# A change to a kernel

A Trainium2 kernel in Tile for eight cores. Each change is traced through the code before it is run; then its result is given, and at the end why.

## The inputs

From the reference program:

~~~python
D_MODEL = 1024
BATCH = 1
SEQ = 1024
DEPTH = 1
DEC_BATCH = 1
DEC_SEQ = 256
PAST_LEN = 128
GRID_W = 64
WIN_H = 8
WIN_W = 16
NA_HEADS = 8
NA_HEAD_DIM = 64
D_NA = NA_HEADS * NA_HEAD_DIM
RWKV_HEADS = 8
RWKV_HEAD_DIM = 64
D_RWKV = RWKV_HEADS * RWKV_HEAD_DIM
DECAY_LORA = 64
ICLR_LORA = 64
GATE_LORA = 128
N_DIR = 2
D_FF = 4 * D_MODEL
N_BRANCH = 2
D_SHIFT = 3 * D_RWKV + N_DIR * DECAY_LORA + N_DIR * ICLR_LORA + GATE_LORA
D_IN = 3 * D_NA + D_SHIFT + N_BRANCH * D_MODEL
RMS_EPS = 1e-6
GN_EPS = 64e-5
kernel_name = 'hybrid_natten_rwkv7_encoder'
_drawn_inputs = setup_float32
def setup_float32(seed: int = 0) -> dict:
    key = jax.random.key(0)
    ks = jax.random.split(key, 32)
    f32 = jnp.float32
    def nrm(k, shape, scale):
        return jax.random.normal(k, shape, f32) * scale
    return {
        'x_prompt': nrm(ks[0], (BATCH, SEQ, D_MODEL), 1.0),
        'x_sample': nrm(ks[1], (DEC_BATCH, DEC_SEQ, D_MODEL), 1.0),
        'w_in': nrm(ks[2], (DEPTH, D_MODEL, D_IN), D_MODEL ** -0.5),
        'b_gate': nrm(ks[3], (DEPTH, N_BRANCH * D_MODEL), 0.1),
        'rpb': nrm(ks[4], (DEPTH, NA_HEADS, 2 * WIN_H - 1, 2 * WIN_W - 1), 0.1),
        'mu_prev': jax.random.uniform(ks[5], (DEPTH, D_SHIFT), f32, 0.0, 0.5),
        'mu_next': jax.random.uniform(ks[6], (DEPTH, D_SHIFT), f32, 0.0, 0.5),
        'w0': jax.random.uniform(ks[7], (DEPTH, N_DIR, D_RWKV), f32, -6.0, -0.5),
        'w2': nrm(ks[8], (DEPTH, N_DIR, DECAY_LORA, D_RWKV), 0.1),
        'a0': nrm(ks[9], (DEPTH, N_DIR, D_RWKV), 0.1),
        'a2': nrm(ks[10], (DEPTH, N_DIR, ICLR_LORA, D_RWKV), 0.1),
        'g2': nrm(ks[11], (DEPTH, GATE_LORA, D_RWKV), GATE_LORA ** -0.5),
        'k_k': 0.85 + nrm(ks[12], (DEPTH, D_RWKV), 0.02),
        'k_a': 1.0 + nrm(ks[13], (DEPTH, D_RWKV), 0.02),
        'r_k': nrm(ks[14], (DEPTH, RWKV_HEADS, RWKV_HEAD_DIM), 0.1),
        'ln_w': 1.0 + nrm(ks[15], (DEPTH, D_RWKV), 0.02),
        'ln_b': nrm(ks[16], (DEPTH, D_RWKV), 0.02),
        'w_proj_a': nrm(ks[17], (DEPTH, D_NA, D_MODEL), D_NA ** -0.5),
        'w_proj_b': nrm(ks[18], (DEPTH, D_RWKV, D_MODEL), D_RWKV ** -0.5),
        'w_out': nrm(ks[19], (DEPTH, D_MODEL, D_MODEL), D_MODEL ** -0.5),
        'w_up': nrm(ks[20], (DEPTH, D_MODEL, D_FF), D_MODEL ** -0.5),
        'w_down': nrm(ks[21], (DEPTH, D_FF, D_MODEL), D_FF ** -0.5),
        'norm_pre_mix': 1.0 + nrm(ks[22], (DEPTH, D_MODEL), 0.02),
        'norm_post_mix': 1.0 + nrm(ks[23], (DEPTH, D_MODEL), 0.02),
        'norm_pre_ffn': 1.0 + nrm(ks[24], (DEPTH, D_MODEL), 0.02),
        'norm_post_ffn': 1.0 + nrm(ks[25], (DEPTH, D_MODEL), 0.02),
    }
def setup_float32(seed=0):
    import zlib
    import numpy as np
    out = dict(_drawn_inputs(seed))
    spreads = {}
    factors = {'k_k': 10.674,
     'k_a': 3.349,
     'ln_w': 11.079,
     'ln_b': 12.224,
     'norm_post_mix': 10.631,
     'norm_pre_ffn': 39.087,
     'norm_post_ffn': 58.468,
     'rpb': 6.24}
    for name, (base, spread) in spreads.items():
        noise = np.random.default_rng([zlib.crc32(name.encode()), seed]).standard_normal(out[name].shape)
        drawn = base * np.exp(spread * noise) if base else spread * noise
        out[name] = __import__('jax').numpy.asarray(drawn.astype(out[name].dtype))
    for name, factor in factors.items():
        out[name] = (out[name] * factor).astype(out[name].dtype)
    return out
def setup_inputs():
    return {k: jnp.asarray(v).astype(jnp.bfloat16) for k, v in setup_float32(0).items()}
~~~

## The kernel

This version passes the check below. Parts that the changes do not touch are left out, as marked.

~~~python
import math
from concourse import mybir
import concourse.bass as bass
from concourse.replica_groups import get_cc_xor_peer_info
F32 = mybir.dt.float32
BF = mybir.dt.bfloat16
AF = mybir.ActivationFunctionType
ALU = mybir.AluOpType
AX = mybir.AxisListType
G8 = [list(range(8))]
ENG = mybir.EngineType
EIGHT = ("core_a", "core_b", "hbm")
KAP = 0.5 * math.exp(-0.5)
EPS = 1e-6
GN_EPS = 64e-5
NEG = -1e30
def input_shard_spec():
    return {
        "rpb": (None, EIGHT, None, None),
        "w0": (None, None, EIGHT),
        "w2": (None, None, None, EIGHT),
        "a0": (None, None, EIGHT),
# ... lines 23 to 30 left out
def kernel(tc, ins, outs):
    nc = tc.nc
    V, S, P, T, SP = nc.vector, nc.scalar, nc.gpsimd, nc.tensor, nc.sync
    pid = nc.partition_id()
    w_in = ins["w_in"][0]
    with tc.sbuf_pool(name="keep", bufs=1) as kp, \
# ... lines 37 to 39 left out
            tc.tile_pool(name="dr", bufs=1, space=bass.MemoryType.DRAM) as dr:
        def pa(shape, dt=F32):
            return psA.tile(shape, dt, name="pa", tag="pa")
        def pn(shape, dt=F32):
            return psN.tile(shape, dt, name="pn", tag="pn")
        def pr(shape, dt=F32):
            return psR.tile(shape, dt, name="pr", tag="pr")
        w_upa = kp.tile([128, 8, 2048], BF, name="w_upa")
        w_out = kp.tile([128, 8, 1024], BF, name="w_out")
        wpa = kp.tile([128, 4, 1024], BF, name="wpa")
        wpb = kp.tile([128, 4, 1024], BF, name="wpb")
        ident = kp.tile([128, 128], BF, name="ident")
        ones = kp.tile([128, 128], BF, name="ones")
        prm = kp.tile([128, 64], F32, name="prm")
        gvecf = prm[:, 0:32].rearrange("p (a k) -> p a k", a=4)
        gates = kp.tile([128, 8, 2, 160], BF, name="gates")
        tpa = kp.tile([128, 8, 160], BF, name="tpa")
        xoT = kp.tile([128, 8, 160], BF, name="xoT")
        rxA = kp.tile([128, 4, 160], BF, name="rxA")
        rxB = kp.tile([128, 4, 160], BF, name="rxB")
        cst = kp.tile([128, 4], F32, name="cst")
        pwk = kp.tile([128, 2], F32, name="pwk")
        V.memset(pwk[:], -0.5)
        with tc.sbuf_pool(name="mix", bufs=1) as mp, tc.sbuf_pool(name="mix2", bufs=2) as mp2:
            sqk = mp.tile([128, 1280], BF, name="sqk")
            nkk = mp.tile([128, 1280], BF, name="nkk")
            ta = mp.tile([128, 1280], BF, name="ta")
            bb = mp.tile([128, 1280], BF, name="bb")
            kd = mp.tile([128, 1280], BF, name="kd")
            sg = mp.tile([128, 10, 128], BF, name="sg")
            E13 = mp.tile([128, 2560], BF, name="E13")
            E1, E3 = E13[:, 0:1280], E13[:, 1280:2560]
            E2 = mp.tile([128, 1280], BF, name="E2")
            sst = mp.tile([128, 10], F32, name="sst")
            pc = mp.tile([128, 20], F32, name="pc")
            hoc = mp.tile([128, 8, 160], BF, name="hoc")
            kS = mp.tile([128, 1280], BF, name="kS")
            rS = mp.tile([128, 1280], BF, name="rS")
            qv = mp.tile([128, 1280], BF, name="qv")
            kv = mp.tile([128, 1284], BF, name="kv")
            AR = mp.tile([128, 20, 2, 64], BF, name="AR")
            Bt = mp.tile([128, 20, 64], BF, name="Bt")
            Kt = mp.tile([128, 20, 64], BF, name="Kt")
            G1 = mp.tile([128, 20, 3, 64], BF, name="G1")
            L0 = [mp.tile([128, 4, 64], BF, name="L0_%d" % g) for g in range(5)]
            T0 = [mp.tile([128, 4, 64], BF, name="T0_%d" % g) for g in range(5)]
            D = [slice(0, 64), slice(64, 128)]
            TT, Lc = {}, {}
            def bc(ap, n):
                return ap.unsqueeze(1).broadcast_to([128, n] + list(ap.shape[1:]))
            def gsl(g):
                return slice(4 * g, 4 * g + 4)
            def cl(g):
                return [(j, 4 * g + j) for j in range(4)]
            with tc.sbuf_pool(name="early", bufs=1) as ep, tc.sbuf_pool(name="early2", bufs=2) as ep2:
                xop = ep.tile([128, 1024], BF, name="xop")
                xos = ep.tile([36, 1024], BF, name="xos")
                wlo = ep.tile([128, 8, 384], BF, name="wlo")
                prow = ep.tile([48, 128], BF, name="prow")
                prow2 = ep.tile([16, 128], BF, name="prow2")
                V.memset(cst[:, 0:1], EPS)
                S.activation(cst[:, 3:4], cst[:, 0:1], AF.Tanh)
                P.memset(ones[:], 1.0)
                P.affine_select(out=ident[:], in_=ones[:], pattern=[[-1, 128]], compare_op=ALU.is_equal, fill=0.0,
                                base=0, channel_multiplier=1)
                mkh = ep.tile([36, 8], F32, name="mkh")
# ... lines 106 to 117 left out
                wh = ep.tile([128, 3, 8, 128], BF, name="wh")
                halves = [(1536, 2048), (512, 2560), (0, 1024)]
                def load_wh(m):
                    for h, b in enumerate(halves[m]):
                        SP.dma_start(out=wh[:, m, :, 64 * h:64 * h + 64],
                                     in_=w_in[:, bass.ds(pid * 64 + b, 64)].rearrange("(k p) n -> p k n", p=128))
# ... lines 124 to 133 left out
                for i, nm in enumerate(("mu_prev", "mu_next")):
                    src = ins[nm][0][0:1536].rearrange("(a c) -> a c", a=3)[:, bass.ds(pid * 64, 64)]
                    P.dma_start(out=p2v[7 + 3 * i:10 + 3 * i], in_=src.unsqueeze(1).broadcast_to([3, 2, 64]))
                def prow2_rest():
                    P.dma_start(out=prow2[6:7, :], in_=ins["a0"][0].flatten().unsqueeze(0))
                    for i, ap in enumerate((ins["k_k"][0:1, :], ins["k_a"][0:1, :], ins["r_k"][0])):
                        P.dma_start(out=p2v[13 + i:14 + i], in_=ap.unsqueeze(1).broadcast_to([1, 2, 64]))
                w0r = mp.tile([1, 128], BF, name="w0r")
                SP.dma_start(out=w0r[:], in_=ins["w0"][0].flatten().unsqueeze(0))
                w2bd = mp.tile([128, 128], BF, name="w2bd")
                a2bd = mp.tile([128, 128], BF, name="a2bd")
                g2s = mp.tile([128, 64], BF, name="g2s")
                V.memset(w2bd[:], 0.0)
                V.memset(a2bd[:], 0.0)
                for d in range(2):
                    SP.dma_start(out=a2bd[64 * d:64 * d + 64, 64 * d:64 * d + 64], in_=ins["a2"][0, d])
                    SP.dma_start(out=w2bd[64 * d:64 * d + 64, 64 * d:64 * d + 64], in_=ins["w2"][0, d])
                padr = ep.tile([64, 15, 128], BF, name="padr")
                V.memset(padr[:], 0.0)
                SP.dma_start(out=padr[:, :, 48:79], in_=ins["rpb"][0, 0].partition_broadcast(64))
                scr = dr.tile([64, 15 * 128], BF, name="scr")
                SP.dma_start(out=scr[:], in_=padr[:].rearrange("p a b -> p (a b)"))
                Bq = mp.tile([128, 15, 64], BF, name="Bq")
# ... lines 157 to 160 left out
                lnw = mp.tile([128, 64], BF, name="lnw")
                lnb = mp.tile([128, 64], BF, name="lnb")
# ... lines 163 to 168 left out
                def sel(out, in_, n, base, cm, step, op, fill):
                    P.affine_select(out=out, in_=in_, pattern=[[step, n]], compare_op=op, fill=fill, base=base,
                                    channel_multiplier=cm)
                zro = w_out[:, 0, 0:512]
                V.memset(zro[:], 0.0)
                bgh = mp.tile([128, 16], F32, name="bgh")
                hTp = ep.tile([128, 8, 8, 128], BF, name="hTp")
                hTs = ep.tile([128, 8, 8, 32], BF, name="hTs")
                elp = mp.tile([128, 3, 8, 128], BF, name="elp")
                els = mp.tile([128, 3, 8, 32], BF, name="els")
                oss = ep.tile([128, 2], F32, name="oss")
                V.memset(oss[:], 1.0)
                dgo = ep.tile([128, 164], BF, name="dgo")
                pw = mp.tile([128, 16], F32, name="pw")
                V.memset(pw[:], -0.5)
                PIECES = [(0, 512, 1, range(0, 4)), (512, 512, 513, range(4, 8)), (1024, 256, 1026, range(8, 10))]
                ho = ep.tile([128, 8, 164], BF, name="ho")
                msr = tc.manual_schedule(engines={ENG.PE, ENG.Activation, ENG.DVE, ENG.Pool})
                msr.__enter__()
                def warm(n):
                    ps = pn([128, 512])
                    for _ in range(n):
                        T.matmul(ps[:], lhsT=zro[:, 0:128], rhs=zro[:], start=True, stop=True)
# ... lines 192 to 198 left out
                tri = mp.tile([128, 4, 128], BF, name="tri")
                P.memset(tri[:], 0.0)
                for q in range(2):
                    ps_ = slice(64 * q, 64 * q + 64)
                    o1 = ones[ps_, 0:64]
                    sel(tri[ps_, 0, ps_], o1, 64, 0, -1, 1, ALU.is_ge, 0.0)
                    sel(tri[ps_, 1, ps_], o1, 64, 0, -1, 1, ALU.is_gt, 0.0)
# ... lines 206 to 219 left out
                for k0 in (0, 2, 4, 6):
# ... lines 221 to 225 left out
                    if k0 % 4 == 0:
                        V.tensor_tensor(out=ho[:, k0:k0 + 2, :], in0=ps[:],
                                        in1=gvecf[:, 0, k0:k0 + 2].unsqueeze(2).broadcast_to([128, 2, 164]), op=ALU.mult)
                    else:
                        for q in range(2):
# ... lines 231 to 244 left out
                csh = mp.tile([128, 6], F32, name="csh")
                def cshift(o, ab):
                    V.tensor_tensor(out=csh[:, o:o + 3], in0=ab[0], in1=ab[1], op=ALU.add)
                    V.tensor_scalar(out=csh[:, o:o + 3], in0=csh[:, o:o + 3], scalar1=-1.0, scalar2=1.0, op0=ALU.mult, op1=ALU.add)
# ... lines 249 to 254 left out
                lsh = ep.tile([128, 3, 162], F32, name="lsh")
# ... lines 256 to 262 left out
                mlp = ep.tile([128, 3, 128], BF, name="mlp")
                mls = ep.tile([128, 3, 32], BF, name="mls")
# ... lines 265 to 284 left out
                elsf = els[:].rearrange("p m r t -> p m (r t)")
                def lora(m, t0, n):
                    return elpf[:, m, t0:t0 + n] if t0 < 1024 else elsf[:, m, t0 - 1024:t0 - 1024 + n]
                for k0, n in ((0, 3), (3, 3), (6, 2)):
# ... lines 289 to 302 left out
                rk_b = mp.tile([128, 1], BF, name="rk_b")
                V.tensor_copy(out=rk_b[:], in_=prm[:, 63:64])
                cshift(0, mu_h)
                mrk = mp.tile([128, 3], F32, name="mrk")
# ... lines 307 to 309 left out
                cq = mp.tile([128, 4], F32, name="cq")
# ... lines 311 to 313 left out
                id2 = mp.tile([128, 64], BF, name="id2")
                nid2 = mp.tile([128, 64], BF, name="nid2")
                cen = mp.tile([128, 64], BF, name="cen")
                D3 = ep.tile([128, 3, 128], BF, name="D3")
                DV = mp.tile([128, 3, 128], BF, name="DV")
# ... lines 319 to 327 left out
                mk = mp.tile([128, 2, 64], F32, name="mk")
                mkl = mp.tile([128, 64], F32, name="mkl")
                def consts():
                    V.tensor_scalar(out=mk[0:64, 0, :], in0=tri[0:64, 1, 0:64], scalar1=-1.0, scalar2=None, op0=ALU.mult)
                    V.tensor_scalar(out=mk[64:128, 0, :], in0=tri[64:128, 3, 64:128], scalar1=-1.0, scalar2=None, op0=ALU.mult)
                    V.tensor_copy(out=mk[0:64, 1, :], in_=tri[0:64, 0, 0:64])
                    V.tensor_copy(out=mk[64:128, 1, :], in_=tri[64:128, 2, 64:128])
                    V.tensor_scalar(out=mkl[0:64, :], in0=tri[0:64, 3, 0:64], scalar1=-1.0, scalar2=None, op0=ALU.mult)
                    V.tensor_scalar(out=mkl[64:128, :], in0=tri[64:128, 1, 64:128], scalar1=-1.0, scalar2=None, op0=ALU.mult)
                rkr = ep.tile([128, 1284], BF, name="rkr")
# ... lines 338 to 340 left out
                SEGS = [[(0, 511, 1)], [(511, 512, 512)], [(1023, 1, 1024), (1024, 256, 1026)]]
                H0, H1 = slice(0, 64), slice(64, 128)
                def hT_(k, t0, n):
                    return hTp[:, k].rearrange("p r t -> p (r t)")[:, t0:t0 + n] if t0 < 1024 else hTs[:, k].rearrange("p r t -> p (r t)")[:, 0:n]
                hps = [pa([128, 512]), pa([128, 512]), pn([128, 512])]
                def hp_mm(ps, m, pi_, k0, k1):
                    t0, n, hc, tl = PIECES[pi_]
                    for k in range(k0, k1):
                        T.matmul(ps[:, 0:n], lhsT=wh[:, m, k, :], rhs=hT_(k, t0, n), start=(k == 0), stop=(k == 7))
                def head_proj(m, pi_):
                    t0, n, hc, tl = PIECES[pi_]
                    if m == 0:
                        ps = hps[pi_]
# ... lines 354 to 362 left out
                shp = {}
                def sh_mm(p):
                    pk_, pr_ = pr([128, 512]), pr([128, 512])
                    a_ = SEGS[p][0][0]
                    for t0, n, hc in SEGS[p]:
                        for i, o in enumerate((0, -1, 1)):
                            for h, ps in ((H1, pk_), (H0, pr_)):
                                T.matmul(ps[:, t0 - a_:t0 - a_ + n], lhsT=D3[h, i, :], rhs=rkr[h, hc + o:hc + o + n],
                                         start=(i == 0), stop=(i == 2))
                    shp[p] = (a_, SEGS[p][-1][0] + SEGS[p][-1][1], pk_, pr_)
                def sh_ev(p):
                    a_, b_, pk_, pr_ = shp[p]
                    S.copy(kS[:, a_:b_], pk_[:, 0:b_ - a_])
                    V.tensor_copy(out=rS[:, a_:b_], in_=pr_[:, 0:b_ - a_])
                def sqk_(p):
                    a_, b_ = shp[p][0:2]
                    S.activation(sqk[0:64, a_:b_], kS[0:64, a_:b_], AF.Square, scale=kk_c[0:64, :])
                def hp_steps():
                    for m in (1, 2):
                        for p in range(3):
                            t0, n, hc, tl = PIECES[p]
                            ps = pa([128, 512])
                            for k in range(0, 8, 2):
                                hp_mm(ps, m, p, k, k + 2)
                                if k == 6 and m == 1:
                                    S.copy(kv[:, hc:hc + n], ps[:, 0:n])
                                elif k == 6:
                                    S.activation(qv[:, t0:t0 + n], ps[:, 0:n], AF.Copy, scale=cst[:, 2:3])
                                yield
                hst = hp_steps()
                def gate_steps(ms):
                    for m in ms:
                        ps = pr([128, 160])
                        for k in range(8):
                            T.matmul(ps[:], lhsT=w_upa[:, k, 128 * m:128 * m + 128], rhs=hoc[:, k, :], start=(k == 0), stop=(k == 7))
                            if k % 4 == 3:
                                if k == 7:
                                    S.activation(gates[:, m % 8, m // 8, :], ps[:], AF.Tanh, bias=bgh[:, m:m + 1], scale=0.5)
                                yield
                def hs(n=1):
                    for _ in range(n):
                        next(hst, None)
                def gate_m(m):
                    ps = pa([128, 160])
                    for k in range(8):
                        T.matmul(ps[:], lhsT=w_upa[:, k, 128 * m:128 * m + 128], rhs=hoc[:, k, :],
                                 start=(k == 0), stop=(k == 7))
                    S.activation(gates[:, m % 8, m // 8, :], ps[:], AF.Tanh, bias=bgh[:, m:m + 1], scale=0.5)
                def gate_half(b):
                    V.tensor_scalar(out=gates[:, :, b, :], in0=gates[:, :, b, :], scalar1=0.5, scalar2=0.5, op0=ALU.mult, op1=ALU.add)
                def gate_fin(b):
                    for j in (2 * b, 2 * b + 1):
                        P.tensor_copy(out=w_upa[:, 0, 512 * j:512 * j + 1], in_=rxB[:, 0, 0:1] if b else rxA[:, 0, 0:1])
                        SP.dma_start(out=w_upa[:, :, 512 * j:512 * j + 512], in_=wupv[:, :, 512 * j:512 * j + 512])
                def prod(p):
                    a, b = ((0, 8), (8, 16), (16, 20))[p]
                    c3 = lambda t, a, b: t[:, 64 * a:64 * b].rearrange("p (c s) -> p c s", s=64)
                    V.tensor_tensor(out=AR[:, a:b, 0, :], in0=c3(nkk, a, b), in1=c3(E2, a, b), op=ALU.mult)
                    V.tensor_tensor(out=Bt[:, a:b, :], in0=c3(bb, a, b), in1=c3(E3, a, b), op=ALU.mult)
                    V.tensor_tensor(out=AR[:, a:b, 1, :], in0=c3(rS, a, b), in1=c3(E1, a, b), op=ALU.mult)
                    V.tensor_tensor(out=Kt[:, a:b, :], in0=c3(kd, a, b), in1=c3(E3, a, b), op=ALU.mult)
                def kk_a(p):
                    t0, n, hc, tl = PIECES[p]
                    c_ = slice(tl[0], tl[0] + len(tl))
                    pss = pn([128, 10])
                    for i in tl:
                        T.matmul(pss[:, i:i + 1], lhsT=sqk[0:64, 128 * i:128 * i + 128], rhs=ones[0:64, 0:1], start=True, stop=True)
                    V.tensor_scalar(out=sst[:, c_], in0=pss[:, c_], scalar1=1e-12, scalar2=None, op0=ALU.add)
                    P.tensor_tensor(out=sst[:, c_], in0=sst[:, c_], in1=pw[:, c_], op=ALU.pow)
                def kk_b(p):
                    t0, n, hc, tl = PIECES[p]
                    ps = pn([128, 512])
                    for j, i in enumerate(tl):
                        dg = ep2.tile([128, 128], BF, name="dgk", tag="dgk")
                        V.tensor_scalar(out=dg[:], in0=ident[:], scalar1=sst[:, i:i + 1], scalar2=None, op0=ALU.mult)
                        T.matmul(ps[:, 128 * j:128 * j + 128], lhsT=ones[:], rhs=dg[:], start=True, stop=True)
                    V.scalar_tensor_tensor(out=nkk[:, t0:t0 + n], in0=kS[:, t0:t0 + n], scalar=kk_c, in1=ps[:, 0:n],
                                           op0=ALU.mult, op1=ALU.mult)
                def iclr(p):
                    t0, n, hc, tl = PIECES[p]
                    ps = pr([128, 512])
                    T.matmul(ps[:, 0:n], lhsT=a2bd[:], rhs=lora(1, t0, n), start=True, stop=True)
                    S.activation(ta[:, t0:t0 + n], ps[:, 0:n], AF.Tanh, bias=cq[:, 0:1], scale=0.5)
                    P.tensor_scalar(out=kd[:, t0:t0 + n], in0=ta[:, t0:t0 + n], scalar1=cq[:, 1:2], scalar2=cq[:, 2:3], op0=ALU.mult, op1=ALU.add)
                    S.activation(bb[:, t0:t0 + n], ta[:, t0:t0 + n], AF.Copy, bias=0.5, scale=0.5)
                def kb(p):
                    t0, n, hc, tl = PIECES[p]
                    sl = slice(t0, t0 + n)
                    V.tensor_tensor(out=kd[:, sl], in0=kd[:, sl], in1=kS[:, sl], op=ALU.mult)
                    V.tensor_tensor(out=bb[:, sl], in0=bb[:, sl], in1=nkk[:, sl], op=ALU.mult)
                def decay(p):
                    t0, n, hc, tl = PIECES[p]
                    ps = pr([128, 512])
                    for j, i in enumerate(tl):
                        cs = slice(128 * j, 128 * j + 128)
                        T.matmul(ps[:, cs], lhsT=lora(0, 128 * i, 128), rhs=w2bd[:], start=True, stop=False)
                        T.matmul(ps[:, cs], lhsT=ones[0:1, :], rhs=w0r[:], start=False, stop=True)
                    th = ep2.tile([128, 512], F32, name="th", tag="th")
                    S.activation(th[:, 0:n], ps[:, 0:n], AF.Tanh, scale=0.5)
                    sgv = sg[:, tl[0]:tl[0] + len(tl), :].rearrange("p a b -> p (a b)")
                    V.tensor_scalar(out=sgv, in0=th[:, 0:n], scalar1=1.0, scalar2=None, op0=ALU.add)
                def tri_mm(p):
                    t0, n, hc, tl = PIECES[p]
                    pi = pr([128, 512])
                    pe = pr([128, 512])
                    for j, i in enumerate(tl):
                        cs = slice(128 * j, 128 * j + 128)
                        for d in range(2):
                            hs = slice(64 * d, 64 * d + 64)
                            T.matmul(pi[hs, cs], lhsT=sg[:, i, hs], rhs=tri[:, 2 * d, :], start=True, stop=True)
                            T.matmul(pe[hs, cs], lhsT=sg[:, i, hs], rhs=tri[:, 2 * d + 1, :], start=True, stop=True)
                    sl = slice(t0, t0 + n)
                    S.activation(E2[:, sl], pe[:, 0:n], AF.Exp, scale=-KAP)
                    S.activation(E1[:, sl], pi[:, 0:n], AF.Exp, scale=-KAP)
                    S.activation(E3[:, sl], pi[:, 0:n], AF.Exp, scale=KAP)
                def gram(g):
                    p1 = pr([128, 4, 2, 64])
                    p3 = pr([128, 4, 64])
                    for j, c in cl(g):
                        for d in range(2):
                            T.matmul(p1[D[d], j], lhsT=Bt[D[d], c, :], rhs=AR[D[d], c], start=True, stop=True)
                        for d in range(2):
                            T.matmul(p3[D[d], j], lhsT=AR[D[d], c, 0, :], rhs=Bt[D[d], c, :], start=True, stop=True)
                    V.tensor_tensor(out=G1[:, gsl(g), 0:2, :], in0=p1[:], in1=bc(mk[:], 4), op=ALU.mult)
                    V.tensor_tensor(out=L0[g][:], in0=p3[:], in1=bc(mkl[:], 4), op=ALU.mult)
                    TT[g] = T0[g]
                    P.tensor_tensor(out=TT[g][:], in0=G1[:, gsl(g), 0, :], in1=bc(id2[:], 4), op=ALU.add)
                def bq_mask():
                    bh = Bq[0:64]
                    P.affine_select(out=bh[:, :, 0:48], in_=bh[:, :, 0:48], pattern=[[0, 15], [1, 48]], compare_op=ALU.is_ge,
                                    fill=NEG, base=8, channel_multiplier=-1)
                    P.affine_select(out=bh[:, :, 16:64], in_=bh[:, :, 16:64], pattern=[[0, 15], [-1, 48]], compare_op=ALU.is_gt,
                                    fill=NEG, base=8 - 16, channel_multiplier=1)
                    P.tensor_copy(out=Bq[64:128], in_=bh)
                consts()
                warm(4)
                for p in range(3):
                    hp_mm(hps[p], 0, p, 0, 4)
                head_proj(0, 0)
                head_proj(0, 1)
                sh_mm(0)
                head_proj(0, 2)
                sh_ev(0)
                sqk_(0)
                sh_mm(1)
                sh_ev(1)
                decay(0)
                sqk_(1)
                kk_a(0)
                decay(1)
                iclr(0)
                sh_mm(2)
                sh_ev(2)
                sqk_(2)
                for f, p in ((tri_mm, 0), (kk_b, 0), (kk_a, 1), (kk_a, 2), (iclr, 1), (kb, 0), (prod, 0), (decay, 2), (iclr, 2), (tri_mm, 1), (bq_mask, None),
                             (kk_b, 1), (kb, 1), (gram, 0), (prod, 1), (tri_mm, 2), (kk_b, 2), (gram, 1), (kb, 2), (gram, 3), (prod, 2),
                             (gram, 2)):
                    if p is None:
                        f()
                        continue
                    f(p)
                    hs()
                hs(24)
                for nm, t in (("w_proj_a", wpa), ("w_proj_b", wpb)):
                    P.tensor_copy(out=t[:, 0, 0:1], in_=elp[:, 0, 0, 0:1])
                    SP.dma_start(out=t[:], in_=ins[nm][0].rearrange("(p g) n -> p g n", g=4))
                P.tensor_copy(out=w_out[:, 0, 0:1], in_=elp[:, 0, 0, 0:1])
                SP.dma_start(out=w_out[:], in_=ins["w_out"][0].rearrange("(k p) n -> p k n", p=128))
            with tc.sbuf_pool(name="ca", bufs=1, reuse_waits="tile") as ca:
                e1c = E1.rearrange("p (c s) -> p c s", s=64)
                V.tensor_copy(out=pc[0:64, :], in_=e1c[0:64, :, 63])
                V.tensor_copy(out=pc[64:128, :], in_=e1c[64:128, :, 0])
                Vd = ca.tile([128, 20, 64], BF, name="Vd")
                vt = ca.tile([128, 10, 64], BF, name="vt")
                pcol = lambda t: t + 1 if t < 1024 else t + 2
                def v_tok(g):
                    ps = pa([128, 4, 64])
                    for j in range(4):
                        t0 = pcol(64 * (4 * g + j))
                        for i, o in enumerate((0, -1, 1)):
                            for d in range(2):
                                T.matmul(ps[64 * d:64 * d + 64, j, :], lhsT=kv[64:128, t0 + o:t0 + o + 64], rhs=DV[64:128, i, 0:64],
                                         start=(i == 0), stop=(i == 2))
                    S.copy(Vd[:, 4 * g:4 * g + 4, :], ps[:])
                def v_pl(a, b):
                    ps = pr([128, 8, 64])
                    for i_ in range(a, b):
                        t0 = pcol(128 * i_)
                        for i, o in enumerate((0, -1, 1)):
                            T.matmul(ps[:, i_ - a, :], lhsT=kv[64:128, t0 + o:t0 + o + 128], rhs=DV[64:128, i, 64:128],
                                     start=(i == 0), stop=(i == 2))
                    S.copy(vt[:, a:b, :], ps[:, 0:b - a, :])
                vn = ca.tile([128, 10, 64], BF, name="vn")
                vo = ca.tile([128, 7, 64], BF, name="vo")
                def v_na(dst, n, c0):
                    ps = pn([128, 8, 64])
                    for i in range(n):
                        T.matmul(ps[:, i, :], lhsT=qv[64:128, c0 + 128 * i:c0 + 128 * i + 128], rhs=id2[64:128, :], start=True, stop=True)
                    S.copy(dst, ps[:, 0:n, :])
                mna = ca.tile([64, 8, 160], BF, name="mna")
                st = ca.tile([128, 10, 4], F32, name="st")
                Bqf = Bq[:].rearrange("p a b -> p (a b)")
                na_st = {}
                BqS = ca.tile([128, 15, 64], BF, name="BqS")
                P.memset(BqS[64:128, 0, :], 0.0)
                P.tensor_copy(out=BqS[0:64], in_=Bq[0:64])
                P.tensor_copy(out=BqS[64:128, 1:15, :], in_=Bq[0:64, 0:14, :])
                BqSf = BqS[:].rearrange("p a b -> p (a b)")
                def na_a(i):
                    samp = i >= 8
                    nk = 256 if samp else 512
                    ps = pr([128, 512])
                    wins, drs = [], []
                    for h in range(2):
                        r = 2 * (i - 8) + h if samp else 2 * i + h
                        wins.append(0 if samp else min(max(r - 4, 0), 8))
                        drs.append(wins[h] - r + 7)
                    b_ = (Bqf, BqSf)[drs[0] - drs[1]]
                    T.matmul(ps[:, 0:nk], lhsT=ident[:], rhs=b_[:, 64 * drs[0]:64 * drs[0] + nk], start=True, stop=False)
                    base, kbase = (1024, 1026) if samp else (0, 1)
                    for h in range(2):
                        r, rs = (2 * (i - 8) + h if samp else 2 * i + h), wins[h]
                        T.matmul(ps[64 * h:64 * h + 64, 0:nk], lhsT=qv[0:64, base + 64 * r:base + 64 * r + 64],
                                 rhs=kv[0:64, kbase + 64 * rs:kbase + 64 * rs + nk], start=False, stop=True)
                    na_st[i] = [samp, nk, wins, ps]
                Pms = [ca.tile([128, 512], BF, name="Pm%d" % i) for i in range(3)]
                def na_max(i):
                    samp, nk, wins, ps = na_st[i]
                    V.tensor_reduce(out=st[:, i, 0:1], in_=ps[:, 0:nk], axis=AX.X, op=ALU.max, negate=True)
                def na_exp(i):
                    samp, nk, wins, ps = na_st[i]
                    Pms.append(Pms.pop(0))
                    Pm = Pms[0]
                    S.activation(Pm[:, 0:nk], ps[:, 0:nk], AF.Exp, bias=st[:, i, 0:1], accum_out=st[:, i, 1:2])
                    na_st[i][3] = Pm
                def na_b2(i):
                    V.reciprocal(out=st[:, i, 2:3], in_=st[:, i, 1:2])
                    dg = mp2.tile([128, 128], BF, name="dgn", tag="dgn")
                    P.tensor_scalar(out=dg[:], in0=ident[:], scalar1=st[:, i, 2:3], scalar2=None, op0=ALU.mult)
                    na_st[i].append(dg)
                def na_c(i):
                    samp, nk, wins, Pm, dg = na_st[i]
                    pt = pn([128, 4, 128])
                    for j in range(nk // 128):
                        T.matmul(pt[:, j, :], lhsT=Pm[:, 128 * j:128 * j + 128], rhs=dg[:], start=True, stop=True)
                    na_st[i][3] = pt
                def na_d(i):
                    nk, pt = na_st[i][1], na_st[i][3]
                    PT = mp2.tile([128, 4, 128], BF, name="PT", tag="PT")
                    V.tensor_copy(out=PT[:, 0:nk // 128, :], in_=pt[:, 0:nk // 128, :])
                    na_st[i][3] = PT
# ... lines 614 to 628 left out
                def na_f(i):
                    po = na_st[i][3]
                    if i >= 8:
                        q0 = 4 * (i - 8)
                        S.copy(mna[:, q0:q0 + 4, 128:160], po[:].rearrange("p (a b) -> p a b", b=32))
                    else:
                        S.copy(mna[:, i, 0:128], po[:])
                sends = []
                def na_send():
                    sends.append(cc2.remote_dma_broadcast_einops(rxA[:], mna[:], remote_sem=cc2.sems[0], rearrange="R (l g) S t -> S (R l) g t",
                                                                 sizes=dict(g=4, l=16)))
                def pa_m(m):
                    ps = pr([128, 160])
                    for g in range(4):
                        T.matmul(ps[:], lhsT=wpa[:, g, 128 * m:128 * m + 128], rhs=rxA[:, g, :], start=(g == 0), stop=(g == 3))
                    V.tensor_tensor(out=tpa[:, m, :], in0=ps[:], in1=gates[:, m, 0, :], op=ALU.mult)
                pfill = [lambda m=m: pa_m(m) for m in range(8)]
                def filler(*qs):
                    for q in qs:
                        if q:
                            q.pop(0)()
                with tc.sbuf_pool(name="cb", bufs=1, reuse_waits="tile") as cb, \
                        tc.sbuf_pool(name="cb2", bufs=2, reuse_waits="tile") as cb2:
                    G2 = cb.tile([128, 20, 2, 64], BF, name="G2")
                    Ktok = ta[:].rearrange("p (c s) -> p c s", s=64)
                    X = E13[:].rearrange("p (c a s) -> p c a s", a=2, s=64)
                    T1 = [cb.tile([128, 4, 64], BF, name="T1_%d" % g) for g in range(5)]
                    WZ = cb.tile([128, 20, 2, 64], BF, name="WZ")
                    GQ = cb.tile([128, 20, 2, 64], BF, name="GQ")
                    Hs = cb.tile([128, 20, 64], F32, name="Hs")
                    Sst = sg[:].rearrange("p a (b s) -> p (a b) s", s=64)
                    GO = [0, 3, 1, 2, 4]
                    def sq_p(it, g):
# ... lines 662 to 669 left out
                        Ln = cb2.tile([128, 4, 2, 64], BF, name="Lc%d" % g, tag="Lc%d" % g)
# ... lines 671 to 675 left out
                    def sq_t(it, g):
                        Ln = Lc[g]
                        pt = pn([128, 4, 64])
                        for j in range(4):
                            for d in range(2):
                                T.matmul(pt[D[d], j], lhsT=Ln[D[d], j, 0, :], rhs=TT[g][D[d], j], start=True, stop=True)
                        Tn = (T1, T0)[it % 2][g]
                        V.tensor_tensor(out=Tn[:], in0=pt[:], in1=TT[g][:], op=ALU.add)
                        TT[g] = Tn
                    def side_a(g):
                        p2 = pa([128, 4, 2, 64])
                        for j, c in cl(g):
                            for d in range(2):
                                T.matmul(p2[D[d], j], lhsT=Kt[D[d], c, :], rhs=AR[D[d], c], start=True, stop=True)
                        V.tensor_tensor(out=G2[:, gsl(g)], in0=p2[:], in1=bc(mk[:], 4), op=ALU.mult)
                    def side_b(g):
                        pkb = pa([128, 2, 4, 64])
                        for j, c in cl(g):
                            for d in range(2):
                                T.matmul(pkb[D[d], 0, j], lhsT=Bt[D[d], c, :], rhs=id2[D[d], :], start=True, stop=True)
                            for d in range(2):
                                T.matmul(pkb[D[d], 1, j], lhsT=Kt[D[d], c, :], rhs=id2[D[d], :], start=True, stop=True)
                        V.tensor_copy(out=G1[:, gsl(g), 2, :], in_=pkb[:, 0])
                        V.tensor_copy(out=Ktok[:, gsl(g)], in_=pkb[:, 1])
                    def side_c(g):
                        px = pa([128, 4, 2, 64])
                        for j, c in cl(g):
                            for d in range(2):
                                T.matmul(px[D[d], j, 0], lhsT=AR[D[d], c, 0, :], rhs=nid2[D[d], :], start=True, stop=True)
                            for d in range(2):
                                T.matmul(px[D[d], j, 1], lhsT=G2[D[d], c, 0, :], rhs=Vd[D[d], c, :], start=True, stop=True)
                        S.copy(X[:, gsl(g)], px[:])
                    def wz_(g):
                        pw_ = pr([128, 4, 2, 64])
                        for j, c in cl(g):
                            for d in range(2):
                                T.matmul(pw_[D[d], j], lhsT=TT[g][D[d], j], rhs=X[D[d], c], start=True, stop=True)
                        S.copy(WZ[:, gsl(g)], pw_[:])
                    def gq_(g):
# ... lines 715 to 717 left out
                        for j, c in cl(g):
                            for d in range(2):
                                T.matmul(pg[D[d], j, 0], lhsT=WZ[D[d], c, 0, :], rhs=G1[D[d], c, 2, :], start=True, stop=False)
                            for d in range(2):
                                T.matmul(pg[D[d], j, 0], lhsT=id2[D[d], :], rhs=id2[D[d], :], start=False, stop=True)
                        for j, c in cl(g):
                            for d in range(2):
                                T.matmul(ph[D[d], j], lhsT=G1[D[d], c, 2, :], rhs=WZ[D[d], c, 1, :], start=True, stop=False)
                            for d in range(2):
                                T.matmul(ph[D[d], j], lhsT=Ktok[D[d], c, :], rhs=Vd[D[d], c, :], start=False, stop=True)
                        for j, c in cl(g):
                            for d in range(2):
                                T.matmul(pg[D[d], j, 1], lhsT=WZ[D[d], c, 0, :], rhs=G1[D[d], c, 1, :], start=True, stop=False)
                            for d in range(2):
                                T.matmul(pg[D[d], j, 1], lhsT=id2[D[d], :], rhs=AR[D[d], c, 1, :], start=False, stop=True)
                        S.copy(GQ[:, gs], pg[:])
                        V.tensor_tensor(out=Hs[:, gs], in0=ph[:], in1=pc[:, gs].unsqueeze(2).broadcast_to([128, 4, 64]), op=ALU.mult)
                    gs_ = gate_steps(range(0, 16))
                    def gstep(n=1):
                        for _ in range(n):
                            next(gs_, None)
                    prod = bb
                    bon = ca.tile([128, 10], F32, name="bon")
                    Gw = E2[:, 0:640].rearrange("p (a s) -> p a s", s=64)
                    Gb = E2[:, 640:1280].rearrange("p (a s) -> p a s", s=64)
                    P.tensor_tensor(out=prod[:], in0=rS[:], in1=kd[:], op=ALU.mult)
                    def gb_0():
                        ps = pr([128, 10])
                        for i in range(10):
                            T.matmul(ps[:, i:i + 1], lhsT=prod[:, 128 * i:128 * i + 128], rhs=rk_b[:], start=True, stop=True)
                        V.tensor_copy(out=bon[:], in_=ps[:])
                        P.tensor_tensor(out=Gb, in0=vt[:], in1=bon[:].unsqueeze(2).broadcast_to([128, 10, 64]), op=ALU.mult)
                        P.tensor_tensor(out=Gb, in0=Gb, in1=bc(lnb[:], 10), op=ALU.add)
                    def gb_1(a, b):
                        ps = pr([128, 8, 64])
                        for i in range(a, b):
                            T.matmul(ps[:, i - a, :], lhsT=lora(2, 128 * i, 128), rhs=g2s[:], start=True, stop=True)
                        gl = ca.tile([128, b - a, 64], BF, name="gl%d" % a)
                        S.copy(gl[:], ps[:, 0:b - a, :])
                        P.tensor_tensor(out=Gw[:, a:b, :], in0=gl[:], in1=bc(lnw[:], b - a), op=ALU.mult)
                        P.tensor_tensor(out=Gb[:, a:b, :], in0=gl[:], in1=Gb[:, a:b, :], op=ALU.mult)
# ... lines 759 to 763 left out
                    NL = 29
                    n_mx, n_act, n_b2, n_pe = {}, {}, {}, {}
                    NO = (3, 4, 0, 1, 2, 5, 6, 7, 8, 9)
# ... lines 767 to 778 left out
                    def run(tab, n):
                        for f, i in tab.get(n, []):
                            f(i)
                    for n_ in range(NL):
                        run(n_mx, n_)
                        if n_ < len(steps):
                            sq_p(*steps[n_])
                        run(n_act, n_)
# ... lines 787 to 789 left out
                        if n_ == 0:
                            gram(4)
                        if n_ >= 2 and side:
                            f_, g_ = side.pop(0)
# ... lines 794 to 806 left out
                    yc = cb.tile([128, 10, 64], F32, name="yc")
                    ysq = cb.tile([128, 10, 64], F32, name="ysq")
                    yss = cb.tile([128, 10], F32, name="yss")
                    orw = sqk[:, 0:640].rearrange("p (a s) -> p a s", s=64)
                    mrw = ca.tile([64, 8, 160], BF, name="mrw")
                    def pairs(t, q0):
                        v = t[:, 0:8].rearrange("p (a b) s -> p a b s", b=2) if len(t.shape) == 3 else t[:, 0:8].rearrange("p (a b) -> p a b", b=2)
                        return v[:, 1:3] if q0 else v[:, 0:4:3]
                    YP = [([8, 9], lambda t: t[:, 8:10]), ([2, 3, 4, 5], lambda t: pairs(t, 1)), ([0, 1, 6, 7], lambda t: pairs(t, 0))]
                    ypv = {}
                    ypp = {}
                    def y_a0(p):
                        tl_, sl_ = YP[p]
                        py = ypp[p] = pr([128, len(tl_), 64])
                        for q, i in enumerate(tl_):
                            for c in (2 * i, 2 * i + 1):
                                o = py[D[c % 2], q, :]
                                T.matmul(o, lhsT=G1[:, c, 1, :], rhs=WZ[:, c, 1, :], start=(q == 0), stop=False)
                                T.matmul(o, lhsT=G2[:, c, 1, :], rhs=Vd[:, c, :], start=False, stop=False)
                    def y_a(p):
                        tl_, sl_ = YP[p]
                        if p not in ypp:
                            y_a0(p)
                        py = ypp[p]
                        for q, i in enumerate(tl_):
                            for c in (2 * i, 2 * i + 1):
                                T.matmul(py[D[c % 2], q, :], lhsT=GQ[:, c, 1, :], rhs=Sst[:, c, :], start=False, stop=(q == len(tl_) - 1))
                        ypv[p] = py[:] if len(tl_) == 2 else py[:].rearrange("p (a b) s -> p a b s", b=2)
                        S.activation(sl_(ysq), ypv[p], AF.Square)
                    def y_b(p):
                        tl_, sl_ = YP[p]
                        V.tensor_reduce(out=sl_(yss), in_=sl_(ysq), axis=AX.X, op=ALU.add)
                        V.tensor_scalar(out=sl_(yss), in0=sl_(yss), scalar1=1.0 / 64, scalar2=GN_EPS, op0=ALU.mult, op1=ALU.add)
                        P.tensor_tensor(out=sl_(yss), in0=sl_(yss), in1=sl_(pw), op=ALU.pow)
                        V.tensor_tensor(out=sl_(yc), in0=ypv[p], in1=sl_(Gw), op=ALU.mult)
                    def y_c(p):
                        tl_, sl_ = YP[p]
                        bcs = [128] + list(sl_(yss).shape[1:]) + [64]
                        E_ = V if p == 2 else P
                        E_.tensor_tensor(out=sl_(yc), in0=sl_(yc), in1=sl_(yss).unsqueeze(len(bcs) - 1).broadcast_to(bcs), op=ALU.mult)
                        E_.tensor_tensor(out=sl_(orw), in0=sl_(yc), in1=sl_(Gb), op=ALU.add)
                    def y_d(p):
                        tl_, sl_ = YP[p]
                        po = pr([64, 4, 128])
                        for q, i in enumerate(tl_):
                            T.matmul(po[:, q, :], lhsT=orw[:, i, :], rhs=ident[:], start=True, stop=True)
                        if len(tl_) == 2:
                            S.copy(mrw[:, :, 128:160], po[:, 0:2, :].rearrange("p a (c t) -> p (a c) t", t=32))
                        else:
                            for h in range(2):
                                i = tl_[2 * h]
                                S.copy(mrw[:, i:i + 2, 0:128], po[:, 2 * h:2 * h + 2, :])
                    def chain(base, n, k):
                        ps = pa([128, 64])
                        for d, c, c2 in ((0, base + k, base + k + 1), (1, base + n - 1 - k, base + n - 2 - k)):
                            T.matmul(ps[D[d]], lhsT=GQ[D[d], c, 0, :], rhs=Sst[D[d], c, :], start=True, stop=True)
                        for d, c, c2 in ((0, base + k, base + k + 1), (1, base + n - 1 - k, base + n - 2 - k)):
                            V.scalar_tensor_tensor(out=Sst[D[d], c2, :], in0=ps[D[d]], scalar=pc[D[d], c:c + 1], in1=Hs[D[d], c, :],
                                                   op0=ALU.mult, op1=ALU.add)
                    cm2 = tc.collective(replica_groups=G8, shared_outs=[rxA[:], rxB[:]], sems=2)
                    cc2 = cm2.__enter__()
                    def fill(k, n):
                        for _ in range(n):
                            if next(gs_, 0) == 0 and k >= 10:
                                filler(pfill)
# ... lines 872 to 920 left out
        with tc.sbuf_pool(name="post", bufs=1, reuse_waits="tile") as pp, tc.sbuf_pool(name="post2", bufs=2, reuse_waits="tile") as pp2:
            w_upb = pp.tile([128, 8, 2048], BF, name="w_upb")
            w_dn = pp.tile([128, 32, 1024], BF, name="w_dn")
            mrg = pp.tile([128, 8, 160], BF, name="mrg")
            x1 = pp.tile([128, 8, 160], BF, name="x1")
            ygt = pp.tile([128, 8, 160], BF, name="ygt")
            yg = ygt
            x1b = x1
            h2 = pp.tile([128, 8, 160], BF, name="h2")
            sq = pp.tile([128, 8, 160], BF, name="sq")
            act = pp.tile([128, 32, 160], BF, name="act")
            yb = h2
            xtp = pp.tile([128, 1024], BF, name="xtp")
            xts = pp.tile([32, 1024], BF, name="xts")
            op_ = pp.tile([128, 1024], BF, name="op_")
            os_ = pp.tile([32, 1024], BF, name="os_")
            nv = pp.tile([128, 16], F32, name="nv")
# ... lines 938 to 944 left out
            GRP = [(0, 3), (3, 3), (6, 2)]
            def tok_sums(src, dst, fac=None):
                f0, f1 = (1.0 / 1024, 1.0 / 1024) if fac is None else (fac[:, 0:1], fac[0:32, 1:2])
                pst = psN.tile([128, 2], F32, name="pn", tag="pn")
                for m in range(8):
                    T.matmul(pst[:, 0:1], lhsT=src[:, m, 0:128], rhs=ones[:, 0:1], start=(m == 0), stop=(m == 7))
                for m in range(8):
                    T.matmul(pst[0:32, 1:2], lhsT=src[:, m, 128:160], rhs=ones[:, 0:1], start=(m == 0), stop=(m == 7))
                V.tensor_scalar(out=dst[:, 0:1], in0=pst[:, 0:1], scalar1=f0, scalar2=EPS, op0=ALU.mult, op1=ALU.add)
                V.tensor_scalar(out=dst[0:32, 1:2], in0=pst[0:32, 1:2], scalar1=f1, scalar2=EPS, op0=ALU.mult, op1=ALU.add)
# ... lines 955 to 977 left out
            d1 = pp.tile([128, 160], BF, name="d1")
            V.tensor_scalar(out=d1[:, 0:128], in0=ident[:], scalar1=nv[:, 0:1], scalar2=None, op0=ALU.mult)
            V.tensor_scalar(out=d1[0:32, 128:160], in0=ident[0:32, 0:32], scalar1=nv[0:32, 1:2], scalar2=None, op0=ALU.mult)
            prb = psN.tile([128, 160], F32, name="pn", tag="pn")
            T.matmul(prb[:, 0:128], lhsT=ones[:], rhs=d1[:, 0:128], start=True, stop=True)
            T.matmul(prb[:, 128:160], lhsT=ones[0:32, :], rhs=d1[0:32, 128:160], start=True, stop=True)
            warm(7)
            prs = pp.tile([128, 160], BF, name="prs")
            S.copy(prs[:], prb[:])
            for m0, n in ((0, 2), (2, 3), (5, 3)):
                ms = slice(m0, m0 + n)
                V.tensor_tensor(out=yg[:, ms, :], in0=yg[:, ms, :], in1=prs[:].unsqueeze(1).broadcast_to([128, n, 160]), op=ALU.mult)
                V.tensor_tensor(out=x1[:, ms, :], in0=yg[:, ms, :], in1=xoT[:, ms, :], op=ALU.add)
                for m in range(m0, m0 + n):
# ... lines 992 to 995 left out
            for i in range(11):
# ... lines 997 to 1003 left out
                rl = pp2.tile([128, 3, 160], BF, name="rl", tag="rl")
# ... lines 1005 to 1024 left out
            KC = 24
            for k in range(KC):
                for m in range(8):
                    T.matmul(pd[m // 3][:, m % 3, :], lhsT=w_dn[:, k, 128 * m:128 * m + 128], rhs=act[:, k, :], start=(k == 0 and m % 3 == 0), stop=False)
            for gi, (m0, n) in enumerate(GRP):
                for m in range(m0, m0 + n):
                    for k in range(KC, 32):
                        T.matmul(pd[m // 3][:, m % 3, :], lhsT=w_dn[:, k, 128 * m:128 * m + 128], rhs=act[:, k, :], start=False, stop=(k == 31 and m == m0 + n - 1))
                S.activation(sq[:, m0:m0 + n, :], pd[gi][:, 0:n, :], AF.Square)
                for m in range(m0, m0 + n):
# ... lines 1035 to 1052 left out
            for h in range(2):
                hs = slice(512 * h, 512 * h + 512)
                V.scalar_tensor_tensor(out=op_[:, hs], in0=tp[h][:].rearrange("p a b -> p (a b)"), scalar=nv[:, 10:11], in1=xtp[:, hs],
                                       op0=ALU.mult, op1=ALU.add)
                S.activation(os_[:, hs], ts[h][0:32].rearrange("p a b -> p (a b)"), AF.Copy, scale=nv[0:32, 11:12])
            V.tensor_tensor(out=os_[:], in0=os_[:], in1=xts[:], op=ALU.add)
            evp = w_upb[:, 0:4, :].rearrange("p a (r n) -> p (a r) n", n=1024)
# ... lines 1060 to 1062 left out
            H = [slice(0, 512), slice(512, 1024)]
            RG = [slice(1, 4), slice(4, 8)]
# ... lines 1065 to 1087 left out
~~~

## The check

Each version is built for the chip and then run in the instruction-level simulator with its race detector on. The run must end, and the outputs must be finite and agree with the reference within bounds. A version can fail by a data race, a semaphore race, a deadlock, NaN or inf, wrong values, a read of memory that it has not written, or a refusal by the build. The simulator fills memory that was never written with NaN and refuses most reads of bytes that still belong to an earlier tile. Tile gives a tile its slot at its first write; tiles of one tag take their slots in the order in which the code first writes them, while other ready work may be reordered; a deadlock over slots is found when the kernel is built.

## Change 1, to the kernel above

~~~diff
--- before.py
+++ after.py
@@ -506,15 +506,21 @@
                 sqk_(0)
                 sh_mm(1)
                 sh_ev(1)
+                hs(1)
                 decay(0)
+                kk_a(0)
+                hs(2)
                 sqk_(1)
-                kk_a(0)
+                iclr(0)
+                tri_mm(0)
+                hs(1)
                 decay(1)
-                iclr(0)
+                hs(1)
+                kk_b(0)
                 sh_mm(2)
                 sh_ev(2)
                 sqk_(2)
-                for f, p in ((tri_mm, 0), (kk_b, 0), (kk_a, 1), (kk_a, 2), (iclr, 1), (kb, 0), (prod, 0), (decay, 2), (iclr, 2), (tri_mm, 1), (bq_mask, None),
+                for f, p in ((kk_a, 1), (kk_a, 2), (iclr, 1), (kb, 0), (prod, 0), (decay, 2), (iclr, 2), (tri_mm, 1), (bq_mask, None),
                              (kk_b, 1), (kb, 1), (gram, 0), (prod, 1), (tri_mm, 2), (kk_b, 2), (gram, 1), (kb, 2), (gram, 3), (prod, 2),
                              (gram, 2)):
                     if p is None:
~~~

### Trace

1. Diff inventory.
   - `hs(1)` is added after `sh_ev(1)`, `hs(2)` after the new `kk_a(0)`, and `hs(1)` before and after `decay(1)`. These touch `hst`, tag "pa", `wh`, `hTp`, `kv`.
   - `kk_a(0)` moves from after `sqk_(1)` to before it. It touches `sqk`, a "pn" tile, `sst`, `pw`.
   - `iclr(0)` moves before `decay(1)`. It touches "pr", `ta`, `kd`, `bb`.
   - `tri_mm(0)` moves from the list to before `decay(1)`. It touches two "pr" tiles, `sg`, `tri`, `E13`, `E2`.
   - `kk_b(0)` moves from the list to before `sh_mm(2)`. It touches "pn", "dgk", `kS`, `sst`, `nkk`.
   - The list loses its first two entries, and with them two `hs()` calls.

2. Count of `hs` steps. `hp_steps` yields 2 × 3 × 4 = 24 times. The old list had 21 entries that are not None and so 21 steps, followed by `hs(24)`. The new code takes 1+2+1+1 = 5 early and 19 in the list, which makes 24, and `next(hst, None)` tolerates the surplus. All projections are therefore still issued before the "ca" pool opens.

3. Are the operands of the earlier `hs` ready? Step one is `hp_mm(ps, 1, 0, 0, 2)`, reading `wh[:, 1, 0:2, :]` and `hTp` rows. `hTp` and `hTs` are already read over every k by the `head_proj(0, p)` group. The calls to `load_wh` are left out, but no printed line between `sh_ev(1)` and the old first `hs()` calls it. The load therefore stands earlier in program order in both versions, and Tile adds the wait.

4. Does the open "pa" tile hold up other work? `hps[0]` and `hps[1]` are "pa" tiles, finished by `head_proj(0, 0)` and `head_proj(0, 1)` as far as the printed order shows. The moved functions take only "pr" or "pn", so nothing else claims "pa" while the group is half done. The fourth step writes `kv[:, 1:513]` by `S.copy` after k=7. Its printed readers (`v_tok`, `v_pl`, `na_a`) come later.

5. `tri_mm(0)`: it reads `sg[:, 0:4]`. `decay(0)` writes `sg[:, 0:4, :]` earlier in the new order. `tri` is built before. Inside `tri_mm` the name `hs` is a local slice, so it does not overwrite the function. Its two "pr" tiles are drained by the three `Exp` activations before the next "pr" use, and the pairs of `sh_mm(0)` and `sh_mm(1)` are already drained by `sh_ev`. This closes.

6. `kk_a(0)`: which columns of `sqk` exist at that point? `PIECES[0]` is `(0, 512, 1, range(0, 4))`, so the matmuls read `sqk[0:64, 128 * i:128 * i + 128]` for i = 0, 1, 2, 3, i.e. columns 0–127, 128–255, 256–383, 384–511. The writer is `sqk_`, with `a_, b_ = shp[p][0:2]`.
   - For p=0, `SEGS[0]` is `[(0, 511, 1)]`, so the bounds are 0 and 0+511 = 511. `sqk_(0)` writes columns 0–510.
   - For p=1, `SEGS[1]` is `[(511, 512, 512)]`, giving columns 511–1022.

   Column 511 comes only from `sqk_(1)`. In the old order `sqk_(1)` preceded `kk_a(0)`; in the new one it follows `kk_a(0)` and `hs(2)`.

7. Can dependency tracking save it? Tile orders a read after writes already traced. `sqk_(1)` is traced after the read, so it becomes a write that waits for the reader. No printed line writes `sqk` earlier: it is allocated as `sqk = mp.tile([128, 1280], BF, name="sqk")` with no memset, and `orw` reuses it much later. Part of `head_proj` is left out; nothing printed suggests that it writes `sqk`.

8. Consequence: the i=3 matmul loads `sqk[0:64, 384:512]` as the stationary operand, with its last column unwritten. Output row 127 of `pss[:, 3:4]` would come from the NaN fill, then pass through the pow into `sst[127, 3]`, and through `dg` and the ones matmul of `kk_b(0)` into `nkk`. The origin is the read of never-written bytes.

9. `kk_b(0)`: it reads `kS[:, 0:512]`. `sh_ev(0)` and `sh_ev(1)` together write columns 0–1022, so `kS` is complete there. The two "dgk" slots rotate in order. Only `sst` is tainted.

10. `iclr(0)`: `lora(1, 0, 512)`, `a2bd` and `cq` were already needed at its old place, and no printed line between the places writes them. `kd` and `bb` are consumed by `kb(0)` later. This closes.

11. Weighing: the fault of step 6 is the same on every schedule, since program order itself puts the read before the only printed write. It is met as a read of unwritten `sqk` column 511, with NaN as its downstream effect. The forecast is a failure by an unwritten read.

Verdict before the run: it reads memory that it has not written, or goes out of bounds (chance of passing: 4 in 100).

### Result

The version read memory that it had not written, or went out of bounds.

~~~text
concourse.bass_interp.WorkerFailure: Worker process crashed during simulation: 2 (exit code 1), 4 (exit code 1), 5 (exit code 1), 6 (exit code 1)
Worker 2 raised RuntimeError: Attempt to read data for sbuf tensor sqk_136 (id: 20) accessed memory that's partially uninitialized
(The other workers' errors are in this exception's `raised`, and on stderr.)
~~~

## Trying a fix

Step 6 found this fault: the message's tensor `sqk_136` is `sqk`, partially uninitialized because column 511 is unwritten when `kk_a(0)` reads columns 384 to 511. Placing `sqk_(1)` before `kk_a(0)` supplies that column and keeps every early call.

~~~diff
--- before.py
+++ after.py
@@ -509,7 +509,7 @@
                 hs(1)
                 decay(0)
+                sqk_(1)
                 kk_a(0)
                 hs(2)
-                sqk_(1)
                 iclr(0)
                 tri_mm(0)
~~~

With `sqk_(0)` and `sqk_(1)` first, columns 0 to 1022 are written before `kk_a(0)`. `kk_a(1)` still follows `sqk_(2)`, which supplies column 1023, and `kS` is complete for `kk_b(0)`. The 24 `hs` steps and their operands are unchanged. The remaining risk is a fault hidden behind the first one, in the early `iclr(0)`, `tri_mm(0)` or the open "pa" group; the operands traced for them are ready, so this weighs little. Chance of passing: 93 in 100.

The patched version passed the check.

The run confirms that the patched order holds in the simulator; on a chip it was not run. It cures the fault: column 511 now has its true value before `kk_a(0)` reads it. No order beyond that dependence is added for the read. Given up is the placing of `kk_a(0)` and `hs(2)` ahead of `sqk_(1)`; the other moves of the change stay. No other place needs mending: `kk_a(1)` and `kk_a(2)` already follow `sqk_(2)`.

## Why change 1 failed

The rule is the stated check on unwritten memory: a write traced after a read cannot supply it. A piece of tokens may be read only once every segment that covers it has been written, and the inner segment edges lie one column before the inner piece edges. Before the change the order `sqk_(1)`, then `kk_a(0)`, protected these lines.

A chip would be harmed too: by the code, token 511's sum of squares would come from whatever bytes lay there, spoiling `sst[127, 3]` and `nkk`. This was not run on a chip.

The trace in hindsight. The forecast was right, and by the real cause. Step 6 decided it, and the run of the patched version bears it out. The recount agrees: 21 old list steps, 5 early plus 19 in the list, 24 in all. Steps 3 and 4 lean on the partly left-out `head_proj`, and step 3 also on unseen `load_wh` calls; the patched version keeps the five early `hs` steps and passed. Step 7's sentence that no printed line writes `sqk` earlier holds, of the columns that `kk_a(0)` reads, only for column 511: `sqk_(0)` has written columns 0 to 510 by then. Its doubt, whether an unseen line writes that column, is settled by the message. The NaN path of step 8 was not run, because the read itself stopped the run.

To carry over. When a reorder moves a consumer earlier and its column ranges come from a different table than the producer's, compute every column that it reads, the first and the last included, and check that the producer calls that write them still come before the read.
